# A change to a kernel

A Trainium2 kernel in Tile. Each change is traced through the code before it is run; then its result is given, and at the end why.

## The inputs

From the reference program:

~~~python
D_MODEL = 1024
BATCH = 1
SEQ = 1024
DEPTH = 2
GRID_W = 64
CTX_LEN = 256
N_HEADS = 4
HEAD_DIM = 64
V_DIM = 2 * HEAD_DIM
QK_WIDTH = N_HEADS * 2 * HEAD_DIM
ATTN_WIDTH = N_HEADS * V_DIM
SSM_WIDTH = D_MODEL // 4
SSM_P = 16
SSM_G = SSM_WIDTH // SSM_P
SSM_N = 64
FNET_WIDTH = D_MODEL // 4
FNET_G = 4
FNET_C = FNET_WIDTH // FNET_G
MIX_WIDTH = ATTN_WIDTH + SSM_WIDTH + FNET_WIDTH
IN_WIDTH = 2 * QK_WIDTH + ATTN_WIDTH + SSM_WIDTH + FNET_WIDTH
D_FF = 4 * D_MODEL
Q_BLOCK = 128
ROPE_BASE = 10000.0
EPS = 1e-6
kernel_name = 'hybrid_diffattn_s5_fnet_dit_block'
~~~

The reference program's inputs, by name, type and shape:

~~~text
x: float32 [1, 1024, 1024]
c: float32 [1, 1024]
ctx: float32 [1, 256, 1024]
c_ctx: float32 [1024]
w_mod: float32 [2, 1024, 6144]
b_mod: float32 [2, 6144]
g_norm1: float32 [2, 1024]
w_in: float32 [2, 1024, 2048]
g_qnorm: float32 [2, 64]
g_knorm: float32 [2, 64]
lam_q1: float32 [2, 64]
lam_k1: float32 [2, 64]
lam_q2: float32 [2, 64]
lam_k2: float32 [2, 64]
g_subln: float32 [2, 128]
ssm_a_re: float32 [2, 2, 16, 64]
ssm_a_im: float32 [2, 2, 16, 64]
ssm_log_dt: float32 [2, 2, 16]
ssm_b_re: float32 [2, 2, 16, 64, 16]
ssm_b_im: float32 [2, 2, 16, 64, 16]
ssm_c_re: float32 [2, 2, 16, 16, 64]
ssm_c_im: float32 [2, 2, 16, 16, 64]
ssm_d: float32 [2, 256]
w_glu: float32 [2, 256, 256]
b_glu: float32 [2, 256]
w_fnet: float32 [2, 4, 64, 64]
w_out: float32 [2, 1024, 1024]
g_norm2: float32 [2, 1024]
w_ff1: float32 [2, 1024, 4096]
w_ff2: float32 [2, 4096, 1024]
~~~

## The kernel

This version passes the check below. Parts that the changes do not touch are left out, as marked.

~~~python
import math
from itertools import chain
from contextlib import ExitStack, contextmanager, nullcontext
import numpy as np
import concourse.bacc as bacc
import concourse.bass as bass
import concourse.tile as tile
from concourse import mybir
from concourse.bass_utils import run_bass_kernel_spmd
from concourse.masks import make_identity
F32 = mybir.dt.float32
F32R = mybir.dt.float32r
BF16 = mybir.dt.bfloat16
I32 = mybir.dt.int32
AF = mybir.ActivationFunctionType
ALU = mybir.AluOpType
AX = mybir.AxisListType
DEPTH = 2
D = 1024
SEQ = 1024
CTX = 256
TOK = SEQ + CTX
NH = 4
DH = 64
SG = 16
SN = 64
SP = 16
NCH = TOK // 8
FF = 4096
EPS = 1e-6
KD = D // 128
GROUPS = ((0, 512), (512, 512), (1024, 256))
_INS = ('x', 'c', 'ctx', 'c_ctx', 'w_mod', 'b_mod', 'g_norm1', 'w_in', 'g_qnorm', 'g_knorm',
# ... lines 34 to 39 left out
    row = (t // 64).astype(np.float32)[..., None]
# ... lines 41 to 58 left out
class Block:
    def __init__(self, ctx, tc, io, out):
        self.tc, self.nc, self.io, self.out = tc, tc.nc, io, out
        self.pools = {}
        self.n = 0
        self.smtag = 'sm'
        ctx.enter_context(self.scope(cst=1, psm=1, s5=16, kv=4, w4=8, r2=3, t2=4))
        self.pools['pd'] = ctx.enter_context(tc.tile_pool(name='pd', bufs=1, space=bass.MemoryType.DRAM))
    @contextmanager
    def scope(self, psum=None, **bufs):
        old = dict(self.pools)
        with ExitStack() as ctx:
            for n, b in bufs.items():
                self.pools[n] = ctx.enter_context(self.tc.tile_pool(name=self.nm(n + '_'), bufs=b, reuse_waits='tile'))
            for n, b in (psum or {}).items():
                self.pools[n] = ctx.enter_context(self.tc.tile_pool(
                    name=self.nm(n + '_'), bufs=b, space=bass.MemoryType.PSUM, reuse_waits='tile'))
            yield
        self.pools = old
    def dense(self, f, **bufs):
        return self.scope(psum={'b': 8 - f, 'f': f}, **bufs)
    def nm(self, s):
        self.n += 1
        return f'{s}{self.n}'
    def tl(self, pool, shape, dt=F32):
        return self.pools[pool].tile(list(shape), dt, tag=pool, name=self.nm(pool + '_t'))
    def s5(self, shape, dt=F32):
        return self.tl('s5', shape, dt)
    def w4(self, shape, dt=F32):
        return self.tl('w4', shape, dt)
    def r2(self, shape=(128, 512), dt=F32):
        return self.tl('r2', shape, dt)
    def t2(self, shape=(128, 512), dt=F32):
        return self.tl('t2', shape, dt)
    def bg(self, shape, dt=F32):
        return self.tl('bg', shape, dt)
    def pb(self, shape=(128, 512)):
        return self.tl('b', shape)
    def pf(self, shape=(128, 512)):
        return self.tl('f' if 'f' in self.pools else 'b', shape)
    def psmall(self, shape, tag, bufs, dt=F32):
        return self.pools['psm'].tile(list(shape), dt, tag=tag, name=self.nm(tag), bufs=bufs)
    def sm(self, cols, dt=F32):
        return self.psmall([128, 32], self.smtag, 5, dt)[:, 0:cols]
    def c1(self, shape, name, dt=F32):
        return self.pools['cst'].tile(list(shape), dt, tag=name, name=self.nm(name))
    def dram(self, shape, name):
        return self.pools['pd'].tile(list(shape), F32, tag=name, name=name)
    def rsqrt(self, x, y, n):
        self.nc.gpsimd.tensor_tensor(y, x, self.mhalf[:, 0:n], ALU.pow)
    def exp_exact(self, out, x, n):
        v = self.nc.vector
        k, r, p = (self.sm(n) for _ in range(3))
        e = self.sm(n, I32)
        v.tensor_scalar(r, x, -87.0, 88.7, ALU.max, ALU.min)
        v.tensor_scalar(k, r, 1.4426950408889634, 12582912.0, ALU.mult, ALU.add)
        v.tensor_scalar(k, k, -12582912.0, None, ALU.add)
# ... lines 116 to 122 left out
    def cmul(self, eng, o, a, b, t):
        eng.tensor_tensor(t[0], a[0], b[0], ALU.mult)
        eng.tensor_tensor(t[1], a[1], b[1], ALU.mult)
        eng.tensor_tensor(t[2], a[0], b[1], ALU.mult)
        eng.tensor_tensor(t[3], a[1], b[0], ALU.mult)
        eng.tensor_tensor(o[0], t[0], t[1], ALU.subtract)
        eng.tensor_tensor(o[1], t[2], t[3], ALU.add)
    def split(self, raw, h, l, eng=None):
        self.nc.scalar.copy(h, raw)
        (eng or self.nc.vector).tensor_tensor(l, raw, h, ALU.subtract)
    def load_raw(self):
        nc, io = self.nc, self.io
        dma = nc.sync.dma_start
        scr = self.bg((128, 11, 32))
        ab = self.bg((32, 2, 128))
        rows = self.bg((128, 128))
        bm = self.bg((96, 128))
        small = []
        for j, n in enumerate(('ssm_a_re', 'ssm_a_im')):
            for l in range(2):
                small.append((ab[l * 16:l * 16 + 16, j].rearrange('g (d n) -> g d n', d=2), io[n][l].rearrange('d g n -> g d n')))
        for l in range(2):
            for d in range(2):
                small.append((scr[d * 64:d * 64 + 64, 2, l * 16:l * 16 + 16], io['ssm_log_dt'][l, d:d + 1].to_broadcast([64, 16])))
        small.append((rows[0:8], io['c'].rearrange('o (k p) -> (o k) p', p=128)))
        small.append((rows[8:16], io['c_ctx'].rearrange('(k p) -> k p', p=128)))
        o = 16
        for n, m in (('g_norm1', 16), ('g_norm2', 16), ('b_glu', 4)):
            small.append((rows[o:o + m], io[n].rearrange('l (k p) -> (l k) p', p=128)))
            o += m
        small.append((rows[52:54], io['g_subln']))
        small.append((bm, io['b_mod'].rearrange('l (k p) -> (l k) p', p=128)))
        xv = io['x'].rearrange('o (c i) d -> (o c) i d', i=8)
        cv = io['ctx'].rearrange('o (c i) d -> (o c) i d', i=8)
        raw = []
        for t in range(10):
# ... lines 159 to 165 left out
            for a, b in small[t * 2:t * 2 + 2]:
                dma(a, b)
        return raw, rows, bm, scr, ab
    def setup(self, rows, bm):
        nc, io = self.nc, self.io
        self.idn = self.c1([128, 128], 'idn')
# ... lines 172 to 176 left out
        th = self.bg((16, 128))
        nc.scalar.activation(th, rows[0:16], AF.Tanh, scale=0.5)
        nc.vector.scalar_tensor_tensor(rows[0:16], th, 1.0, rows[0:16], ALU.add, ALU.mult)
        p = self.pb((128, 54))
        nc.tensor.transpose(p, rows[0:54], self.idn[0:54, 0:54])
        self.vc = self.c1([128, 54], 'vc')
        nc.vector.tensor_copy(self.vc, p)
# ... lines 184 to 189 left out
        self.gsub = self.c1([128, 2], 'gsub')
        p = self.pb((128, 96))
        nc.tensor.transpose(p, bm, self.idn[0:96, 0:96])
        self.bmod = self.c1([128, 2, 48], 'bmod')
        nc.vector.tensor_copy(self.bmod, p.rearrange('p (l k) -> p l k', l=2))
        self.mod = [self.c1([128, 48, 2], f'mod{l}') for l in range(DEPTH)]
        self.am = [[self.c1([128, KD, 2], f'am{l}{j}') for j in range(2)] for l in range(DEPTH)]
        self.XD = self.dram([KD, 128, TOK], 'XD')
        self.MD = self.dram([KD, 128, TOK], 'MD')
        self.QD = self.dram([10, 2, 128, 512], 'QD')
        self.KD = self.dram([NH, 2, 128, TOK], 'KD')
        self.UF = self.dram([TOK, 512], 'UF')
        self.HD = self.dram([SG, SP, 8, NCH], 'HD')
        self.PD = [self.dram([8, 128, 2, 4, 128], f'PD{l}') for l in range(DEPTH)]
# ... lines 204 to 208 left out
    def lambdas(self):
        nc, io = self.nc, self.io
        lam = self.bg((128, 4, 2, 64))
        for j, n in enumerate(('lam_q1', 'lam_k1', 'lam_q2', 'lam_k2')):
            nc.sync.dma_start(lam[:, j].rearrange('p l d -> p (l d)'),
                              io[n].rearrange('(o l) d -> o (l d)', o=1).to_broadcast([128, 128]))
        pr = self.bg((128, 2, 2, 64))
        for j in range(2):
            nc.vector.tensor_tensor(pr[:, j], lam[:, 2 * j], lam[:, 2 * j + 1], ALU.mult)
        s = self.sm(4)
        nc.vector.reduce_sum(s.rearrange('p (j l) -> p j l', j=2), pr, axis=AX.X)
        e = self.sm(4)
        self.exp_exact(e, s, 4)
        self.nlam = self.c1([128, 2], 'nlam')
# ... lines 223 to 227 left out
    def xtiles(self):
        t = [self.tl('kv', [128, 2, TOK]) for _ in range(4)]
        return [t[k // 2][:, k % 2] for k in range(KD)]
    def load_x(self, raws):
        nc, io = self.nc, self.io
        X = self.xtiles()
        ssq = self.c1([128, 10], 'ssq0')
        rb = []
        for g, (s, w) in enumerate(GROUPS):
            nt = w // 128
            raw = raws[g * 4:g * 4 + nt]
            for t, r in enumerate(raw):
                jk = self.tl('qk', [128, D], BF16)
                nc.scalar.activation(jk, r, AF.Square, accum_out=ssq[:, g * 4 + t:g * 4 + t + 1])
            for k in range(KD):
                p = self.pb()
                for t in range(nt):
                    nc.tensor.transpose(p[:, t * 128:(t + 1) * 128], raw[t][:, k * 128:(k + 1) * 128], self.idn)
                if k % 2:
                    nc.vector.tensor_copy(X[k][:, s:s + w], p[:, :w])
                else:
                    nc.scalar.copy(X[k][:, s:s + w], p[:, :w])
        ms, rs = self.sm(10), self.sm(10)
        nc.vector.tensor_scalar(ms, ssq, 1.0 / D, EPS, ALU.mult, ALU.add)
        self.rsqrt(ms, rs, 10)
        for g, (s, w) in enumerate(GROUPS):
            rb.append(self.norm_rb(rs[:, g * 4:], w))
        return X, rb
    def mod_apply(self, l, j0, nb, pv):
# ... lines 257 to 262 left out
        for m, gn in ((1, self.gn1), (4, self.gn2)):
            lo, hi = max(j0, m * 8), min(j0 + nb, m * 8 + 8)
            if lo < hi:
                nc.vector.scalar_tensor_tensor(self.am[l][m // 4][:, lo - m * 8:hi - m * 8], self.mod[l][:, lo:hi, :], 1.0,
                                               gn[:, l, lo - m * 8:hi - m * 8].unsqueeze(2).to_broadcast([128, hi - lo, 2]),
                                               ALU.add, ALU.mult)
    def mod_first(self, l):
# ... lines 270 to 281 left out
        for b in range(2):
            ps = [self.pf((4, 512)) for _ in range(2)]
            for k in range(KD):
# ... lines 285 to 294 left out
                for j in range(2):
                    for e in range(2):
                        nc.tensor.matmul(ps[j], cs[:, k], w[e][:, j * 512:j * 512 + 512],
                                         start=(k == 0 and e == 0), stop=(k == KD - 1 and e == 1))
            pt = self.pb((128, 8, 4))
            for j in range(2):
                o = self.tl('qk', (4, 512))
# ... lines 302 to 305 left out
        return W0
    def mod_rest(self, l, blocks, wt, at, dve, n=512, gate=False):
        nc, io = self.nc, self.io
        nb = n // 128
        def reduce(b, acc):
            if gate:
                r = self.sm(8).rearrange('p (i v) -> p i v', v=2)
                for v in range(2):
                    p = self.pf((128, 4, 128))
                    for i in range(nb):
                        nc.tensor.transpose(p[:, i], acc[v][:, i * 128:i * 128 + 128], self.idn)
                    nc.vector.reduce_sum(r[:, :, v], p, axis=AX.X)
                self.mod_apply(l, b * nb, nb, r)
                return
            p = self.pf((128, nb, 2))
            for i in range(nb):
                for v in range(2):
                    nc.tensor.matmul(p[:, i, v:v + 1], acc[v][:, i * 128:i * 128 + 128], self.ones[:, 0:1],
                                     start=(i + v == 0), stop=(i + v == nb), skip_group_check=True)
            self.mod_apply(l, b * nb, nb, p)
        prev = None
        for b in blocks:
            if n < 512 and prev is not None:
                reduce(*prev)
                prev = None
            acc = [at([128, n]) for _ in range(2)]
            for k in range(KD):
                w = wt([128, n])[:, 0:n]
                with self.tc.issue_after(self.fetched.ins) if gate else nullcontext():
                    nc.sync.dma_start(w, io['w_mod'][l, k * 128:(k + 1) * 128, b * n:(b + 1) * n])
                for v in range(2):
# ... lines 337 to 347 left out
                if k % 2 == 1:
                    yield
                if prev is not None and k == 3:
                    reduce(*prev)
                    prev = None
# ... lines 353 to 356 left out
    def mod_pe(self, l, blocks):
        nc, io = self.nc, self.io
        bursts = [(b, hf) for b in blocks for hf in range(2)]
        def load(i):
            b, hf = bursts[i]
            ws = []
            for q in range(4):
                w = self.tl('t2' if i % 2 else ('r2', 'r2', 'r2', 'mw')[q], [128, 512])
                nc.sync.dma_start(w, io['w_mod'][l, (hf * 4 + q) * 128:(hf * 4 + q + 1) * 128, b * 512:b * 512 + 512])
                ws.append(w)
            return ws
        nxt = load(0)
        yield
        for i, (b, hf) in enumerate(bursts):
            ws = nxt
            if i + 1 < len(bursts):
                nxt = load(i + 1)
            if hf == 0:
                p = self.pb()
            for q in range(4):
                nc.tensor.matmul(p[q * 32:q * 32 + 32], self.cw[:, hf * 4 + q], ws[q], start=(hf == 0), stop=(hf == 1),
                                 skip_group_check=True)
            yield
            if hf:
                o = self.bg((128, 512))
                nc.scalar.copy(o, p)
                pt = self.pb((128, 4, 4, 32))
                for j in range(4):
                    nc.tensor.transpose(pt[:, j].rearrange('p q v -> p (q v)'), o[:, j * 128:j * 128 + 128], self.idn)
                r = self.sm(8).rearrange('p (j v) -> p j v', v=2)
                nc.vector.reduce_sum(r, pt[:, :, :, 0:2].rearrange('p j q v -> p j v q'), axis=AX.X)
                self.mod_apply(l, b * 4, 4, r)
                yield
    def norm_rb(self, rs, w):
        nc = self.nc
        dg = self.t2()
        for t in range(w // 128):
            nc.vector.tensor_scalar(dg[:, t * 128:(t + 1) * 128], self.idn, rs[:, t:t + 1], None, ALU.mult)
        rb = self.pb()
        nc.tensor.matmul(rb[:, :w], self.ones, dg[:, :w], start=True, stop=True)
        return rb
    def norm_stats(self, X, s, w):
# ... lines 399 to 401 left out
        for k in range(KD):
# ... lines 403 to 411 left out
            yield
        ps = self.pb((128, nt))
        for t in range(nt):
            nc.tensor.matmul(ps[:, t:t + 1], acc[0][:, t * 128:(t + 1) * 128], self.ones[:, 0:1],
                             start=(t == 0), stop=(t == nt - 1), skip_group_check=True)
        ms, rs = self.sm(nt), self.sm(nt)
        nc.vector.tensor_scalar(ms, ps, 1.0 / D, EPS, ALU.mult, ALU.add)
        self.rsqrt(ms, rs, nt)
        yield
        yield self.norm_rb(rs, w)
    def norm(self, X, H, L, s, w, A, B):
        for rb in self.norm_stats(X, s, w):
            yield
        self.norm_apply(X, H, L, s, w, rb[:, :w], A, B)
        yield
    def norm_apply(self, X, H, L, s, w, rb, A, B, shared=True):
        nc = self.nc
        v = 0 if s < SEQ else 1
        for k in range(KD):
            t = self.t2()
            nc.vector.scalar_tensor_tensor(t[:, :w], X[k][:, s:s + w], A[:, k, v:v + 1], rb, ALU.mult, ALU.mult)
            nc.scalar.activation(H[k][:, s:s + w], t[:, :w], AF.Identity, bias=B[:, k, v:v + 1])
            if shared and k in (1, 4):
                nc.scalar.activation(t[:, :w], t[:, :w], AF.Identity, bias=B[:, k, v:v + 1])
                nc.gpsimd.tensor_tensor(L[k][:, s:s + w], t[:, :w], H[k][:, s:s + w], ALU.subtract)
            else:
                nc.vector.scalar_tensor_tensor(L[k][:, s:s + w], t[:, :w], B[:, k, v:v + 1], H[k][:, s:s + w],
                                               ALU.add, ALU.subtract)
    def norm1(self, X, rb, between):
        with self.tc.high_priority():
            W0 = self.mod_first(0)
            H, L = self.pairs()
            chunks = ((0, 256), (256, 256), (512, 512), (1024, 256))
            for s, w in chunks[:1]:
                self.norm_apply(X, H, L, s, w, rb[0][:, s:s + w], self.am[0][0], self.mod[0][:, 0:8, :], False)
        for s, w in chunks[1:]:
            o = s % 512
            self.norm_apply(X, H, L, s, w, rb[s // 512][:, o:o + w], self.am[0][0], self.mod[0][:, 0:8, :], False)
            if s == 256:
                for _ in between:
                    pass
        return H, L, W0
    def pairs(self):
        t = [self.s5([128, TOK], F32R) for _ in range(2 * KD)]
        return t[0:4] + t[8:12], t[4:8] + t[12:16]
    def spill(self, X):
        for k in range(KD):
            self.nc.sync.dma_start(self.XD[k], X[k])
    def rope_tables(self, l):
# ... lines 461 to 464 left out
        self.gq, self.rope = [], []
        for j, n in enumerate(('g_qnorm', 'g_knorm')):
            g = self.c1([128, 64], f'g{j}')
            nc.sync.dma_start(g, io[n][l:l + 1, :].to_broadcast([128, 64]))
# ... lines 469 to 474 left out
            tb = self.tl('rt', [128, 2, 8, 64])
            for h, (a, w) in enumerate(((cs, g), (sn, gs))):
                w = w.rearrange('p (s d) -> p s d', s=2).unsqueeze(1).to_broadcast([128, 8, 2, 32])
                nc.vector.tensor_tensor(tb[:, h].rearrange('p t (s d) -> p t s d', s=2), a, w, ALU.mult)
            self.rope.append(tb)
    def qk_post(self, p, j, t, dst):
        nc = self.nc
        v = nc.vector
# ... lines 483 to 485 left out
        nc.scalar.activation(sq, p, AF.Square)
        ss, rs = self.sm(8), self.sm(8)
        v.reduce_sum(ss, sq, axis=AX.X)
        v.tensor_scalar(ss, ss, 1.0 / DH, EPS, ALU.mult, ALU.add)
        self.rsqrt(ss, rs, 8)
        if t < 8:
            tc, ts = (self.rope[j][:, h, t].unsqueeze(1).to_broadcast([128, 8, 64]) for h in range(2))
            v.tensor_tensor(dst, n, tc, ALU.mult)
            halves = [x.rearrange('p h (s d) -> p h s d', s=2) for x in (sq, n, ts)]
            v.tensor_tensor(halves[0], halves[1][:, :, ::-1], halves[2], ALU.mult)
            v.tensor_tensor(dst, dst, sq, ALU.add)
        else:
            v.tensor_tensor(dst, n, self.gq[j].unsqueeze(1).to_broadcast([128, 8, 64]), ALU.mult)
        v.tensor_tensor(dst, dst, rs.unsqueeze(2).to_broadcast([128, 8, 64]), ALU.mult)
    def stack(self, dst, x):
        nc = self.nc
        p = self.pb((128, 4, 128))
        for h in range(NH):
            nc.tensor.transpose(p[:, h], x[:, 2 * h:2 * h + 2].rearrange('p m d -> p (m d)'), self.idn)
        st = [self.t2((128, 4, 128), F32R) for _ in range(2)]
        self.split(p, *st)
        for e in range(2):
            nc.sync.dma_start(dst[e], st[e].bitcast(F32))
    def in_weights(self, l, j, ks=range(KD), eng=None):
        W = []
        for k in ks:
            r = self.r2()
            self.fetched = self.nc.sync.dma_start(r, self.io['w_in'][l, k * 128:(k + 1) * 128, j * 512:(j + 1) * 512])
            w = self.w4([128, 2, 512], F32R)
            self.split(r, w[:, 0], w[:, 1], eng)
            W.append(w)
        return W
    def in_proj(self, l, H, L, V, W0, pre):
# ... lines 519 to 521 left out
        for j in (3, 1, 0):
            W = W0 if j == 3 else self.in_weights(l, j)
            for t in range(10):
                if last and t >= 8 and j == 0:
                    continue
                if j == 3 and t and pre is not None:
                    next(pre, None)
                cols = 256 if (last and t >= 8 and j == 3) else 512
                ts = slice(t * 128, (t + 1) * 128)
                p = self.pb()
                n = 0
                for k in range(KD):
                    for a, b in ((H[k], 0), (L[k], 0), (H[k], 1)):
                        nc.tensor.matmul(p[:, :cols], a[:, ts], W[k][:, b, :cols], start=(n == 0), stop=(n == 23))
                        n += 1
                if j < 2:
                    q = self.tl('qk', (128, 8, 64))
                    self.qk_post(p.rearrange('p (h d) -> p h d', h=8), j, t, q)
                    late.append(([self.KD[:, e, :, ts].rearrange('h p c -> p h c') if j else
                                  self.QD[t, e].rearrange('p (h c) -> p h c', h=NH) for e in range(2)], q))
                else:
                    f = self.t2()
                    nc.scalar.copy(f[:, :cols], p[:, :cols])
                    if t < 8:
                        nc.sync.dma_start(self.UF[0:SEQ].rearrange('(p i) c -> i p c', i=8)[7 - t], f)
                    else:
                        for i4 in range(4):
                            r = SEQ + (15 - t - (t - 8) * 3 - i4) * 32
                            nc.sync.dma_start(self.UF[r:r + 32, 0:cols], f[i4 * 32:i4 * 32 + 32, :cols])
                if len(late) > 2:
                    self.stack(*late.pop(0))
                yield
        W = self.in_weights(l, 2)
        for half in range(2):
            for t in range(10):
                ts = slice(t * 128, (t + 1) * 128)
                p = self.pb()
                n = 0
                for k in range(4 * half, 4 * half + 4):
                    for a, b in ((H[k], 0), (L[k], 0), (H[k], 1)):
                        nc.tensor.matmul(p, a[:, ts], W[k][:, b], start=(n == 0), stop=(n == 11))
                        n += 1
                if half == 0:
                    if t % 5 == 0:
                        V.append(self.tl('kv', [128, 5, 512]))
                    nc.scalar.copy(V[t // 5][:, t % 5], p)
                else:
                    v = V[t // 5][:, t % 5]
                    nc.vector.tensor_tensor(v, v, p, ALU.add)
                if t % 2 and late:
                    self.stack(*late.pop(0))
                if t % 2:
                    yield
    def attention(self, l, V):
        nc = self.nc
        ST = []
        def load_k(h):
            ST.append([self.s5([128, TOK], F32R) for _ in range(2)])
            for m in range(2):
                for e in range(2):
                    nc.sync.dma_start(ST[h][m][e * 64:e * 64 + 64].bitcast(F32), self.KD[h, e, m * 64:m * 64 + 64])
        def load_q(t, pool='qs'):
            QS = [self.tl(pool, [128, 2, 4, 128], F32R) for _ in range(2)]
            for e in range(2):
                src = self.QD[t, e].rearrange('(m d) c -> d m c', m=2)
                for r in range(2):
                    dst = QS[e][r * 64:r * 64 + 64].rearrange('p m h c -> p m (h c)')
                    nc.sync.dma_start(dst.bitcast(F32), src)
            return QS
        def scores(h, t, QS, n):
            full = t < 8
            def product(dst, m, a, b):
                for e in range(2):
                    nc.tensor.matmul(dst, QS[e][:, m, h], ST[h][m][:, a:b], start=(e == 0), stop=(e == 1))
            C = self.pb((128, 2, CTX))
            for m in range(2):
                product(C[:, m], m, SEQ, TOK)
            mx = self.psmall([128, 2, 2], 'mx', 4)
            sm = self.psmall([128, 2, 2], 'es', 5)
            nc.vector.tensor_reduce(mx[:, :, 0], C, AX.X, ALU.max, negate=True)
            PR = [E[m][n % 4] for m in range(2)]
            for m in range(2):
                if full:
                    S = self.tl('s', [128, SEQ])
                    for a in (0, 512):
                        product(S[:, a:a + 512], m, a, a + 512)
                    nc.vector.tensor_reduce(mx[:, m, 1:2], S, AX.X, ALU.max, negate=True)
                    nc.vector.tensor_tensor(mx[:, m, 0:1], mx[:, m, 0:1], mx[:, m, 1:2], ALU.min)
                    nc.scalar.activation(PR[m][:, 0:SEQ], S, AF.Exp, bias=mx[:, m, 0:1], accum_out=sm[:, m, 1:2])
                nc.scalar.activation(PR[m][:, SEQ:TOK], C[:, m], AF.Exp, bias=mx[:, m, 0:1], accum_out=sm[:, m, 0:1])
            if full:
                nc.vector.tensor_tensor(sm[:, :, 0], sm[:, :, 0], sm[:, :, 1], ALU.add)
            return PR, sm
        def combine(h, t, PR, sm):
            k0 = 0 if t < 8 else SEQ
            r = self.psmall([128, 2], 'rr', 4)
            nc.vector.reciprocal(r, sm[:, :, 0])
            nc.vector.scalar_tensor_tensor(r[:, 1:2], sm[:, 0, 0:1], r[:, 1:2], self.nlam[:, l:l + 1], ALU.mult, ALU.mult)
            k1 = TOK - (512 if l else 0)
            nc.vector.scalar_tensor_tensor(PR[0][:, k0:k1], PR[1][:, k0:k1], r[:, 1:2], PR[0][:, k0:k1], ALU.mult, ALU.add)
            if k1 < TOK:
                nc.gpsimd.tensor_scalar(PR[1][:, k1:], PR[1][:, k1:], r[:, 1:2], None, ALU.mult)
                nc.gpsimd.tensor_tensor(PR[0][:, k1:], PR[0][:, k1:], PR[1][:, k1:], ALU.add)
            return PR[0], r[:, 0:1]
        def values(h, t, PR, r0, AX4, ssq, n):
            WT = WTS[n % 2]
            full = t < 8
            po = self.pb((128, 384))
            o = po[:, 256:384]
            for s, w in ((SEQ, CTX), (0, 512), (512, 512))[:3 if full else 1]:
                p = po[:, 0:256] if s == SEQ else self.pb()
                for c in range(0, w, 128):
                    nc.tensor.transpose(p[:, c:c + 128], PR[:, s + c:s + c + 128], self.idn)
                nc.scalar.copy(WT[:, s:s + w], p[:, :w])
            ks = (8, 9, 0, 1, 2, 3, 4, 5, 6, 7)[:10 if full else 2]
            for c, kt in enumerate(ks):
                nc.tensor.matmul(o, WT[:, kt * 128:(kt + 1) * 128], V[kt // 5][:, kt % 5, h * 128:(h + 1) * 128],
                                 start=(c == 0), stop=(c == len(ks) - 1))
            nc.vector.tensor_scalar(AX4[:, h], o, r0, None, ALU.mult)
            jk = self.tl('jk', [128, 128])
            nc.scalar.activation(jk, AX4[:, h], AF.Square, accum_out=ssq[:, h:h + 1])
            if h == NH - 1:
                ms, rs = self.sm(4), self.sm(4)
                nc.vector.tensor_scalar(ms, ssq, 1.0 / 128, EPS, ALU.mult, ALU.add)
                self.rsqrt(ms, rs, 4)
                nc.gpsimd.tensor_tensor(AX4, AX4, rs.unsqueeze(2).to_broadcast([128, NH, 128]), ALU.mult)
        def finish(t, AX4, pool='ot'):
            p = self.pb((128, 4, 128))
            for a in range(NH):
                nc.tensor.transpose(p[:, a], AX4[:, a], self.idn)
            OT = self.tl(pool, [128, 4, 128])
            nc.scalar.activation(OT, p, AF.Copy, scale=self.gsub[:, l:l + 1])
            nc.sync.dma_start(self.MD[0:NH, :, t * 128:(t + 1) * 128].rearrange('h p c -> p h c'), OT)
        pend, done = [], []
# ... lines 656 to 660 left out
        E = [[self.s5([128, TOK]) for _ in range(4)] for _ in range(2)]
        ww = self.tl('kv', [128, 2, TOK])
        WTS = [ww[:, i] for i in range(2)]
        for i, t in enumerate(order):
            QS = nxt
# ... lines 666 to 669 left out
            for h in range(NH):
                old = pend.pop(0) if len(pend) > 2 else None
                if old is not None:
                    w = combine(*old[:4])
                pend.append((h, t, *scores(h, t, QS, i * NH + h), AX4, ssq, i * NH + h))
                if old is not None:
                    values(*old[:2], *w, *old[4:])
                if h == 2 and len(done) > 1:
                    finish(*done.pop(0))
                yield
            done.append((t, AX4))
# ... lines 681 to 685 left out
    def ssm_setup(self, scr, raw):
        nc, io = self.nc, self.io
        v = nc.vector
        N = 32
# ... lines 690 to 707 left out
        kr = self.bg([128, 2, 9, N])
        for j, (q, o) in enumerate(((0.25, math.pi / 2), (0.0, 0.0))):
            k, r = kr[:, 0], kr[:, 1]
            v.tensor_scalar(k, ang, 1 / (2 * math.pi), q, ALU.mult, ALU.add)
# ... lines 712 to 716 left out
            v.tensor_scalar(r, r, o, 3.1415925, ALU.add, ALU.min)
            v.tensor_scalar(r, r, -3.1415925, None, ALU.max)
            nc.scalar.activation(cs[:, j], r, AF.Sin)
        e = nc.vector
        PW = self.bg([128, 9, 2, N])
# ... lines 722 to 726 left out
        for a in (1, 2, 4):
            tm = [pw[:, i, 0:a] for i in range(4)]
            src = PW[:, 1:1 + a]
            mul = [PW[:, a, j].unsqueeze(1).to_broadcast([128, a, N]) for j in range(2)]
            dst = PW[:, 1 + a:1 + 2 * a]
            self.cmul(e, (dst[:, :, 0], dst[:, :, 1]), (src[:, :, 0], src[:, :, 1]), mul, tm)
        den, nr, t0, t1 = (scr[:, 7 + i] for i in range(4))
        ab = (PW[:, 1, 0], PW[:, 1, 1])
# ... lines 735 to 739 left out
        e.tensor_scalar(nr, ab[0], -1.0, None, ALU.add)
        for j, (a, b, op) in enumerate(((nr, ab[1], ALU.add), (ab[1], nr, ALU.subtract))):
            e.tensor_tensor(t0, a, ar, ALU.mult)
            e.tensor_tensor(t1, b, ai, ALU.mult)
# ... lines 744 to 749 left out
        for l in range(2):
            ls = slice(l * 16, l * 16 + 16)
            PT = self.bg([128, 2, 8, 2, SG])
            for a in range(2):
# ... lines 754 to 757 left out
        WT = self.tl('pt', [128, 26, 2, N])
# ... lines 759 to 763 left out
        for i, o, n, k in ((0, 2, 2, 1), (0, 4, 4, 2), (0, 8, 4, 3), (4, 12, 4, 3), (16, 18, 2, 5), (16, 20, 4, 6), (16, 24, 2, 7)):
            tm = [pw[:, j, 0:n] for j in range(4)]
            mul = [cs[:, j, k + 1].unsqueeze(1).to_broadcast([128, n, N]) for j in range(2)]
            src, dst = WT[:, i:i + n], WT[:, o:o + n]
            self.cmul(e, (dst[:, :, 0], dst[:, :, 1]), (src[:, :, 0], src[:, :, 1]), mul, tm)
        for l in range(2):
            for b in (0, 4):
                WS = self.tl('pu', [128, 4, 52, 2])
                nc.scalar.copy(WS, WT[:, :, :, l * 16 + b * 2:l * 16 + b * 2 + 8].rearrange('p k j (b g) -> p b (k j) g', g=2))
                nc.sync.dma_start(self.WD[l][b:b + 4].rearrange('b p k j g -> p b (k j g)'), WS.rearrange('p b k g -> p b (k g)'))
    def ssm_weights(self, l, dma):
        nc, io = self.nc, self.io
        v = nc.vector
        if l == 0:
# ... lines 778 to 782 left out
            v.tensor_copy(self.Dd, p)
        ls = slice(l * 16, l * 16 + 16)
        bb = self.bg((128, 2, SG, SP))
        for j, n in enumerate(('ssm_b_re', 'ssm_b_im')):
            for d in range(2):
                dma.dma_start(bb[d * 64:d * 64 + 64, j], io[n][l, d].rearrange('g n p -> n g p'))
        tb = [self.bg([128, 2, SG, SP]) for _ in range(2)]
        BB = self.bg([128, 2, SG, SP])
# ... lines 791 to 793 left out
        CC = self.bg([128, 2, SG, SP])
        for j, n in enumerate(('ssm_c_re', 'ssm_c_im')):
            for b in range(2):
                r = self.bg((128, 2, 64))
# ... lines 798 to 802 left out
    def ssm_params(self, l, eng, eng2):
        nc = self.nc
        PT = self.tl('pt', [128, 2, 8, 2, SG])
        nc.sync.dma_start(PT, self.TD[l])
        lo, hi = slice(0, 64), slice(64, 128)
        small = 'bh' if 'bh' in self.pools else 'bg'
        def products(b):
            gs = slice(b * 2, b * 2 + 2)
            sh = [128, 2, 8, SP]
            BW = self.tl('bw', [128, 264])
            BC = BW[:, 0:160].rearrange('p (e g q) -> p e g q', e=5, g=2)
            WT = BW[:, 160:264].rearrange('p (k j g) -> p j g k', k=26, j=2)
# ... lines 815 to 821 left out
            BV = self.bg([128, 2, 2, 128])
            R = self.bg([128, 2, 2, 128])
            oo = ([BV[:, j] for j in range(2)], [R[:, :, j] for j in range(2)])
            for h, (a, c, dst) in enumerate(((pv, bb, oo[0]), (pr, cc, oo[1]))):
                o = [d.rearrange('p g (i q) -> p g i q', q=SP) for d in dst]
                for i, op in enumerate((ALU.subtract, ALU.add)):
                    en = nc.vector if l == 0 and h == 1 and b % 2 == 0 else eng
                    en.tensor_tensor(tm[0], a[0], c[i], ALU.mult)
                    en.tensor_tensor(tm[1], a[1], c[1 - i], ALU.mult)
                    en.tensor_tensor(o[i], tm[0], tm[1], op)
            (nc.vector if l == 0 and b % 2 == 0 else eng).tensor_scalar(R[:, :, 1], R[:, :, 1], -1.0, None, ALU.mult)
            eng.tensor_scalar(BC[:, 4], BC[:, 3], -1.0, None, ALU.mult)
            return BC, WT, BV, R
        def kernels(b, BC, WT, BV, R):
            g0 = b * 2
            VT = self.tl(small, [128, 2, 2, 128])
# ... lines 838 to 842 left out
            KF = self.tl(small, [16, 2, 15 * SP])
# ... lines 844 to 861 left out
        def twists(b, BC, WT, BV, R):
            TB = self.tl(small, [128, 2, 2, NCH])
# ... lines 864 to 884 left out
        for b in range(9):
            cur = products(b) if b < 8 else None
            if prev is not None:
                kernels(b - 1, *prev)
                twists(b - 1, *prev)
            prev = cur
            yield
    def ssm(self, l):
        nc, io = self.nc, self.io
        last = l == DEPTH - 1
        c0 = 32 if last else 0
        work = self.tl('kv', [128, 2, 8, NCH])
        HH = work[:, 0]
        ut = self.tl('kv', [128, 2560])
        U = ut[:, 0:2048].rearrange('c (j f) -> c j f', j=8)
        for h in range(2):
            nc.sync.dma_start(U[:, :, h * 128:h * 128 + 128],
                              self.UF[0:SEQ, h * 128:h * 128 + 128].rearrange('(c j) f -> c j f', j=8))
        def x1(i, part=128):
            return work[0:part, 1, 2 * i:2 * i + 2]
        def load(b):
            PA = self.tl('pa', [128, 2, 5, 128])
            nc.sync.dma_start(PA[:, :, 1:5], self.PD[l][b])
            kw = self.KW[l][b]
            for g in range(2):
                w = kw[:, g, 0:128]
                w = bass.AP(w.tensor, w.offset, [(SP, 8), *w.ap])
                nc.sync.dma_start(PA[:, g, 0], w)
            CS = self.bg([128, 2, 2, NCH])
            nc.sync.dma_start(CS, self.CD[l][b])
            return PA, CS
        def states(b, PA, CS):
            g0 = b * 2
            uc = ut[0:32, 2304:2560].rearrange('c (j f) -> c j f', j=8)
            nc.sync.dma_start(uc, self.UF[SEQ:TOK, g0 * 16:g0 * 16 + 32].rearrange('(j c) f -> c j f', c=32))
            UC = x1(2, 32)[:, :, 0:128]
            UM = ut[:, 2048:2304].rearrange('c (g f) -> c g f', g=2)
            for dst, src in ((UC, uc), (UM, U[:, :, g0 * 16:g0 * 16 + 32])):
                for g in range(2):
                    nc.scalar.copy(dst[:, g].rearrange('c (j q) -> c j q', j=8), src[:, :, g * 16:g * 16 + 16])
            p = self.pf((128, 2, NCH))
            for g in range(2):
                nc.tensor.transpose(p[:, g, 0:32], UC[:, g], self.idn[0:32, 0:32])
                nc.tensor.transpose(p[:, g, 32:160], UM[:, g], self.idn)
            UT = x1(b % 2)
            nc.scalar.copy(UT, p)
            VS = self.bg([128, 2, 2, NCH])
            for g in range(2):
                p = self.pf((128, 2, NCH))
                for j in range(2):
                    nc.tensor.matmul(p[:, j], PA[:, g, 1 + j], UT[:, g], start=True, stop=True)
                nc.scalar.copy(VS[0:64, :, g], p[0:64])
                nc.scalar.copy(VS[64:128, :, g, 0:32], p[64:128, :, 0:32][:, :, ::-1])
# ... lines 938 to 951 left out
            S = VS
            nc.vector.memset(S[0:64, :, :, 0:1], 0.0)
            nc.vector.memset(S[64:128, :, :, 31:32], 0.0)
            for j, op in enumerate((ALU.subtract, ALU.add)):
                a, c = T1[:, j], T2[:, 1 - j]
                nc.vector.tensor_tensor(S[0:64, j, :, 1:160], a[0:64, :, 0:159], c[0:64, :, 0:159], op)
                if not last:
                    nc.vector.tensor_tensor(S[64:128, j, :, 0:31], a[64:128, :, 0:31][:, :, ::-1],
                                            c[64:128, :, 0:31][:, :, ::-1], op)
# ... lines 961 to 963 left out
        def readout(b, PA, UT, S):
            g0 = b * 2
            y = self.pf((128, 2, NCH))
            for g in range(2):
                nc.tensor.matmul(y[:, g, c0:], PA[:, g, 0], UT[:, g, c0:], start=True, stop=False)
                nc.tensor.matmul(y[:, g, c0:], PA[:, g, 3], S[:, 0, g, c0:], start=False, stop=False)
                nc.tensor.matmul(y[:, g, c0:], PA[:, g, 4], S[:, 1, g, c0:], start=False, stop=True)
            yv = y[:, :, c0:]
            sq, y4 = (x1(2 + i)[:, :, c0:] for i in range(2))
# ... lines 973 to 984 left out
        for b in range(9):
            cur = (b, states(b, *nxt)) if b < 8 else None
            yield
            if prev is not None:
                readout(prev[0], *prev[1])
            if b < 7:
# ... lines 991 to 994 left out
    def glu(self, l):
# ... lines 996 to 1004 left out
        for o in range(2):
            for (s, w) in GROUPS[:2 if last else 3]:
                hv = [hT[k][:, s // 128:s // 128 + 4, 32:160] if s < SEQ else hT[k][:, :, 0:32] for k in range(2)]
                sh = (128, 4, 128) if s < SEQ else (128, 8, 32)
                z = self.pb(sh)
                for k in range(2):
                    nc.tensor.matmul(z, wg[:, k, o * 128:o * 128 + 128], hv[k], start=(k == 0), stop=(k == 1))
                th = self.w4(sh)
                nc.scalar.activation(th, z, AF.Tanh, bias=self.bgl[:, l, o:o + 1])
                nc.vector.scalar_tensor_tensor(th, th, 1.0, hv[o], ALU.add, ALU.mult)
                nc.sync.dma_start(self.MD[4 + o][:, s:s + w], th.rearrange('p a b -> p (a b)'))
            yield
    def fnet(self, l):
# ... lines 1018 to 1027 left out
        for hf in range(2):
            for s in range(2):
                nc.tensor.matmul(p[:, hf, s], d64[:, s], wb[:, hf], start=True, stop=True)
        BD = self.tl('fb', [128, 2, 256])
        nc.vector.tensor_copy(BD.rearrange('p h c -> p (h c)'), p.rearrange('p h s c -> p (h s c)'))
        MM = self.tl('kv', [128, 2, TOK])
        M = [MM[:, b] for b in range(2)]
        v = nc.vector
        fx = self.UF[0:SEQ, 256:512].rearrange('(h q p) c -> q p h c', h=2, q=4)
        ps = [[self.pf() for _ in range(2)] for _ in range(2)]
        yield
# ... lines 1039 to 1050 left out
        for hf in range(2):
            X = [self.bg([128, 512]) for _ in range(2)]
            for e in range(2):
                nc.scalar.copy(X[e], ps[hf][e])
            P, Q = self.pf((128, 2, 256)), self.pf((128, 2, 256))
            for e in range(2):
                nc.tensor.matmul(P[:, e], BD[:, hf, 0:128], X[e][:, 0:256], start=True, stop=True)
            for e in range(2):
                nc.tensor.matmul(Q[:, e], BD[:, hf, 128:256], X[e][:, 256:512], start=True, stop=True)
            nc.tensor.matmul(Q[:, 0, 0:1], BD[:, hf, 0:128], X[0][:, 256:257], start=True, stop=True, skip_group_check=True)
            pc = self.bg([128, 2, 256])
            nc.scalar.copy(pc, P)
            dst = M[hf][:, 0:SEQ].rearrange('c (i e p) -> c e p i', i=4, e=2)
            pv, qv = (a.rearrange('c e (p i) -> c e p i', i=4) for a in (pc, Q))
            for e in range(2):
                v.tensor_tensor(dst[:, e, 0:64], pv[:, e], qv[:, e], ALU.add)
            v.tensor_tensor(dst[:, 1, 64:128], pv[:, 1, ::-1, ::-1], qv[:, 1, ::-1, ::-1], ALU.subtract)
            v.tensor_tensor(dst[:, 0, 64:128, 1:4], pv[:, 0, ::-1, 3:0:-1], qv[:, 0, ::-1, 3:0:-1], ALU.subtract)
            v.tensor_tensor(dst[:, 0, 65:128, 0], pv[:, 0, 63:0:-1, 0], qv[:, 0, 63:0:-1, 0], ALU.subtract)
            nc.scalar.copy(M[hf][:, 0:1], pc[:, 0, 0:1])
            nc.scalar.copy(M[hf][:, 64:65], Q[:, 0, 0:1])
            yield
        if not last:
            tc_ = self.tl('ft', [128, 2, 512])
            nc.sync.dma_start(tc_, io['k_dftc'])
            f = self.bg([128, 2, 256])
            nc.sync.dma_start(f, self.UF[SEQ:TOK, 256:512].rearrange('(e p) c -> p e c', e=2))
            for hf in range(2):
                p = self.pf()
                for e in range(2):
                    nc.tensor.matmul(p, f[:, e, hf * 128:hf * 128 + 128], tc_[:, e], start=(e == 0), stop=(e == 1))
                X = self.bg([128, 512])
                nc.scalar.copy(X, p)
                p = self.pf((128, 256))
                for e in range(2):
                    nc.tensor.matmul(p, BD[:, hf, e * 128:e * 128 + 128], X[:, e * 256:e * 256 + 256],
                                     start=(e == 0), stop=(e == 1))
                nc.scalar.copy(M[hf][:, SEQ:TOK], p)
            yield
        n = SEQ if last else TOK
        for hf in range(2):
            nc.sync.dma_start(self.MD[6 + hf][:, 0:n], M[hf][:, 0:n])
    def out_proj(self, l, fill):
        nc, io = self.nc, self.io
        groups = GROUPS if l < DEPTH - 1 else ((0, 512), (512, 256), (768, 256))
        X = self.xtiles()
        H, L = self.pairs()
        wo = io['w_out'][l].rearrange('(k p) c -> p k c', p=128)
        def mix(g):
            s, w = groups[g]
            for k in range(KD):
                r = self.r2()
                nc.sync.dma_start(r[:, :w], self.MD[k][:, s:s + w])
                self.split(r[:, :w], H[k][:, s:s + w], L[k][:, s:s + w])
        def weights(c):
            W = [self.tl('w4' if c < 4 else 'wo', [128, KD, 128], F32R) for _ in range(2)]
            for a in range(2):
                r = self.r2((128, 4, 128))
                nc.sync.dma_start(r, wo[:, a * 4:a * 4 + 4, c * 128:(c + 1) * 128])
                self.split(r, W[0][:, a * 4:a * 4 + 4], W[1][:, a * 4:a * 4 + 4])
            return W
        W = {0: weights(0)}
        mix(0)
        norms = []
        for g, (s, w) in enumerate(groups):
            v = 0 if s < SEQ else 1
            norms.append(self.norm(X, H, L, s, w, self.am[l][1], self.mod[l][:, 24:32, :]))
            for c in range(KD):
                if g == 0 and c + 1 < KD:
                    W[c + 1] = weights(c + 1)
                if g < 2 and c == 5:
                    mix(g + 1)
                xs = X[c][:, s:s + w]
                nc.sync.dma_start(xs, self.XD[c][:, s:s + w])
                p = self.pb()
                n = 0
                for k in range(KD):
# ... lines 1128 to 1130 left out
                nc.vector.scalar_tensor_tensor(xs, p[:, :w], self.mod[l][:, 16 + c, v:v + 1], xs, ALU.mult, ALU.add)
                if g == 0 and c == 1:
                    self.rest()
                if g or c > 4:
                    self.step(fill)
                next(norms[g])
# ... lines 1137 to 1139 left out
    def ffn(self, l, X, H, L, pre, fill, tail):
# ... lines 1141 to 1145 left out
        def up(f):
            W = [self.w4([128, KD, 128], F32R) for _ in range(2)]
            for a in range(2):
                r = self.r2((128, 4, 128))
                self.fetched = nc.sync.dma_start(r, w1[:, a * 4:a * 4 + 4, f * 128:(f + 1) * 128])
                self.split(r, W[0][:, a * 4:a * 4 + 4], W[1][:, a * 4:a * 4 + 4])
            return W
        def first(W, hid, g):
            s, w = GROUPS[g]
            p = self.pb()
            q = 0
            for k in range(KD):
                for a, b in ((0, H), (0, L), (1, H)):
                    nc.tensor.matmul(p[:, :w], W[a][:, k], b[k][:, s:s + w], start=(q == 0), stop=(q == 23))
                    q += 1
            t = self.t2()
            nc.scalar.activation(t[:, :w], p[:, :w], AF.Relu)
            nc.vector.tensor_tensor(t[:, :w], p[:, :w], t[:, :w], ALU.mult)
            self.split(t[:, :w], hid[0][:, s:s + w], hid[1][:, s:s + w])
        def down(f):
            W = [self.w4([128, D], F32R) for _ in range(2)]
            for a in range(2):
                r = self.r2()
                nc.sync.dma_start(r, w2[f * 128:(f + 1) * 128, a * 512:(a + 1) * 512])
                self.split(r, W[0][:, a * 512:(a + 1) * 512], W[1][:, a * 512:(a + 1) * 512])
            return W
        def second(parts, c, g):
            s, w = GROUPS[g]
            cs = slice(c * 128, (c + 1) * 128)
            p = self.pb()
            n = 3 * len(parts)
            for q in range(n):
                hid, W = parts[q // 3]
                a, b = ((0, 0), (0, 1), (1, 0))[q % 3]
                nc.tensor.matmul(p[:, :w], W[a][:, cs], hid[b][:, s:s + w], start=(q == 0), stop=(q == n - 1))
            xs = X[c][:, s:s + w]
            nc.vector.scalar_tensor_tensor(xs, p[:, :w], self.mod[l][:, 40 + c, g // 2:g // 2 + 1], xs, ALU.mult, ALU.add)
# ... lines 1183 to 1223 left out
        for _ in range(8):
# ... lines 1225 to 1239 left out
    def store_part(self, X, o, i, a, copy):
        p = self.pb()
        for k in range(4):
            self.nc.tensor.transpose(p[:, k * 128:(k + 1) * 128], X[a * 4 + k][:, i * 128:(i + 1) * 128], self.idn)
        copy(o[:, a * 512:(a + 1) * 512], p)
# ... lines 1245 to 1266 left out
    def step(self, gen, n=1):
        old, self.smtag = self.smtag, 'smf'
        for _ in range(n):
            next(gen, None)
        self.smtag = old
    def mixers(self, l):
        if l == 0:
            with self.scope(pt=1, bh=2, bw=3):
                yield from self.ssm_params(0, self.nc.gpsimd, self.nc.vector)
        with self.scope(fb=1, ft=2):
            yield from self.fnet(l)
        with self.scope(pa=2):
            yield from self.ssm(l)
    def early(self, l):
        with self.scope(bg=3, ac=4):
            yield from self.mod_rest(l, range(12), self.bg, lambda z: self.tl('ac', z), lambda b, v: True, gate=True)
        with self.scope(bg=4, bw=1, pt=1):
            self.ssm_weights(l, self.nc.sync)
            yield
            yield from self.ssm_params(l, self.nc.gpsimd, self.nc.gpsimd)
    def run(self):
        W0 = [None] * DEPTH
        tail = None
        for l in range(DEPTH):
            with self.dense(4, bg=7, qk=3, rope=1, rt=2):
# ... lines 1292 to 1306 left out
                V = []
# ... lines 1308 to 1329 left out
def kernel(**inputs):
# ... lines 1331 to 1334 left out
    io = {n: nc.dram_tensor(f'in_{n}_dram', list(a.shape), F32, kind='ExternalInput').ap() for n, a in arrays.items()}
    shape = list(arrays['x'].shape)
    out = nc.dram_tensor('out_0_dram', shape, F32, kind='ExternalOutput').ap()
# ... lines 1338 to 1344 left out
~~~

## The check

Each version is built for the chip and then run in the instruction-level simulator with its race detector on. The run must end, and the outputs must be finite and agree with the reference within bounds. A version can fail by a data race, a semaphore race, a deadlock, NaN or inf, wrong values, a read of memory that it has not written, or a refusal by the build. The simulator fills memory that was never written with NaN and refuses most reads of bytes that still belong to an earlier tile. Tile gives a tile its slot at its first write; tiles of one tag take their slots in the order in which the code first writes them, while other ready work may be reordered; a deadlock over slots is found when the kernel is built. The race detector takes semaphore waits and drains, with what follows from them, as order. Queue order serves between TensorE's matmuls and transposes, except in the row-tile case below; on another engine it does not order a compute instruction's write after an earlier compute instruction's read, whatever the distance. It also counts as data races, when nothing orders them, two engines on one PSUM bank and 32-partition quadrant, reads included; two matmuls from different row tiles of one tiling mode into one bank and quadrant; and two Pool instructions in which different Q7 cores both read or both write the same 16 partitions, the cores being counted from each operand's start partition. A wait on an engine's compute instruction covers its earlier compute instructions. Most reads of SBUF or PSUM bytes last written under another tensor's name are refused, padding included.

## Change 1, to the kernel above

~~~diff
--- before.py
+++ after.py
@@ -577,9 +577,12 @@
         ST = []
         def load_k(h):
             ST.append([self.s5([128, TOK], F32R) for _ in range(2)])
-            for m in range(2):
-                for e in range(2):
-                    nc.sync.dma_start(ST[h][m][e * 64:e * 64 + 64].bitcast(F32), self.KD[h, e, m * 64:m * 64 + 64])
+            for e in range(2):
+                src = self.KD[h, e].rearrange('(m d) c -> d m c', m=2)
+                for r in range(2):
+                    nc.sync.dma_start(ST[h][e][r * 64:r * 64 + 64, 0:SEQ].rearrange('d (m c) -> d m c', m=2).bitcast(F32),
+                                      src[:, :, r * 512:r * 512 + 512])
+                nc.sync.dma_start(ST[h][e][:, SEQ:TOK].bitcast(F32), self.KD[h, e, :, SEQ:TOK])
         def load_q(t, pool='qs'):
             QS = [self.tl(pool, [128, 2, 4, 128], F32R) for _ in range(2)]
             for e in range(2):
@@ -590,24 +593,42 @@
             return QS
         def scores(h, t, QS, n):
             full = t < 8
-            def product(dst, m, a, b):
-                for e in range(2):
-                    nc.tensor.matmul(dst, QS[e][:, m, h], ST[h][m][:, a:b], start=(e == 0), stop=(e == 1))
-            C = self.pb((128, 2, CTX))
-            for m in range(2):
-                product(C[:, m], m, SEQ, TOK)
+            if full:
+                C = self.pb((128, 2, CTX))
+                S = [self.tl('s', [128, SEQ]) for _ in range(2)]
+            else:
+                C = self.tl('s', [128, SEQ]).rearrange('p (m c) -> p m c', m=2)[:, :, 0:CTX]
+            def product(r, m, q):
+                rows = slice(r * 64, r * 64 + 64)
+                if m == 2:
+                    m, a, w, dst = r, SEQ, CTX, C[:, r]
+                else:
+                    a, w, dst = m * 512, 512, S[m][:, r * 512:r * 512 + 512]
+                e, f = ((0, 0), (1, 0), (0, 1))[q]
+                return nc.tensor.matmul(dst, QS[e][rows, m, h], ST[h][f][rows, a:a + w], start=(q == 0), stop=(q == 2))
+            if full:
+                work = [[(r, m, q) for m in ms for q in range(3)] for r, ms in enumerate(((2, 0, 1), (0, 2, 1)))]
+            else:
+                work = [[(r, 2, q) for q in range(3)] for r in range(2)]
+            at = [0, 0]
+            first = True
+            while work[0] or work[1]:
+                r = 0 if work[0] and (not work[1] or at[0] <= at[1]) else 1
+                x = work[r].pop(0)
+                at[r] += 288 if x[1] == 2 else 544
+                ins = product(*x)
+                if not first:
+                    self.tc.keep_in_program_order(ins)
+                first = False
             mx = self.psmall([128, 2, 2], 'mx', 4)
             sm = self.psmall([128, 2, 2], 'es', 5)
             nc.vector.tensor_reduce(mx[:, :, 0], C, AX.X, ALU.max, negate=True)
             PR = [E[m][n % 4] for m in range(2)]
             for m in range(2):
                 if full:
-                    S = self.tl('s', [128, SEQ])
-                    for a in (0, 512):
-                        product(S[:, a:a + 512], m, a, a + 512)
-                    nc.vector.tensor_reduce(mx[:, m, 1:2], S, AX.X, ALU.max, negate=True)
+                    nc.vector.tensor_reduce(mx[:, m, 1:2], S[m], AX.X, ALU.max, negate=True)
                     nc.vector.tensor_tensor(mx[:, m, 0:1], mx[:, m, 0:1], mx[:, m, 1:2], ALU.min)
-                    nc.scalar.activation(PR[m][:, 0:SEQ], S, AF.Exp, bias=mx[:, m, 0:1], accum_out=sm[:, m, 1:2])
+                    nc.scalar.activation(PR[m][:, 0:SEQ], S[m], AF.Exp, bias=mx[:, m, 0:1], accum_out=sm[:, m, 1:2])
                 nc.scalar.activation(PR[m][:, SEQ:TOK], C[:, m], AF.Exp, bias=mx[:, m, 0:1], accum_out=sm[:, m, 0:1])
             if full:
                 nc.vector.tensor_tensor(sm[:, :, 0], sm[:, :, 0], sm[:, :, 1], ALU.add)
~~~

### Trace

1. The diff, hunk by hunk.
- Hunk 1, `load_k`: still two `s5` tiles [128, TOK] F32R per head. The second index of `ST` now means the split part e, not the map m. Six DMAs per head read `KD[h, e]` in place of four.
- Hunk 2, `scores`, allocation: for `full`, `C` stays one `pb` tile (128, 2, 256), and both `S` tiles of tag `s` are taken up front. For context tiles `C` becomes a view of one `s` tile.
- Hunk 2, `product`: the contraction drops from 128 to 64 partitions (`rows`), with three matmuls per group. A merge loop interleaves r = 0 and r = 1 and calls `keep_in_program_order`.
- Hunk 2, tail: `S` becomes `S[m]` in the reduce and the Exp.

2. Does `load_k` write every byte that `product` reads? `src` is [64 d, 2 m, 1280].
- For r = 0, partitions 0:64, columns m·512 + c receive map m, tokens c.
- For r = 1, partitions 64:128 receive map m, tokens 512 + c.
- The last DMA fills columns 1024:1280 on all 128 partitions in the (m d) order of `KD`, so partitions r·64.. hold map r of the context keys.

All 128 × 1280 elements of each tile are written under the tile's own name. The partition dim stays first on the SBUF side, and dtypes match through `bitcast(F32)`. No unwritten read arises here.

3. Are the products right? `load_q` puts the same `src` on both partition halves, so `QS[e][rows, m, h]` is part e of map m for either r.
- Latent keys: `ST[h][f][rows, m*512:m*512+512]` is map m, tokens r·512.., and `dst = S[m][:, r*512:r*512+512]` is the same token range.
- Context keys: `m = r`, so Q map r meets K map r and lands in `C[:, r]`.
- The pairs (0,0), (1,0), (0,1) give hi·hi + lo·hi + hi·lo. The old code, with hi and lo of K stacked over 128 partitions, also had lo·lo. That term is second order in the split residual, and `in_proj` uses the same three pairs.

Both operands start at partition 0 or both at 64, so each matmul is a 64-row tile at row 0 or row 64. The mapping holds.

4. PSUM banks. A bank is 2 KiB per partition, 512 fp32.
- Full `C`: 2 × 256 × 4 B = 2048 B, one bank. `C[:, 0]` is bytes 0..1023 and `C[:, 1]` bytes 1024..2047 of that same bank.
- `S[m]`: 1024 × 4 B = 4096 B, two banks. r = 0 writes the first, r = 1 the second.
- Context `C`: the rearrange gives 512 columns per m, so `C[:, 0]` sits in the first bank and `C[:, 1]` in the second.

Every output has 128 partitions (the query columns of `QS`), so all four quadrants are written.

5. The merge loop for a full tile, with `work[0]` over maps (2, 0, 1) and `work[1]` over (0, 2, 1). `at` is given after each issue.
- 1: r0 C0 q0, [288, 0]. 2: r1 S0 q0, [288, 544].
- 3: r0 C0 q1, [576, 544]. 4: r1 S0 q1, [576, 1088].
- 5: r0 C0 q2, [864, 1088]. 6: r0 S0 q0, [1408, 1088].
- 7: r1 S0 q2, [1408, 1632]. 8: r0 S0 q1, [1952, 1632].
- 9: r1 C1 q0, [1952, 1920]. 10: r1 C1 q1, [1952, 2208].
- 11: r0 S0 q2, [2496, 2208]. 12: r1 C1 q2, [2496, 2496].
- 13 to 18: S1, alternating r0 and r1, ending at [4128, 4128].

The count is 18, nine per row tile, as the lists require.

6. Does a `start` clear another open group's bits? The Trainium skill, page "PSUM — Partial Sum Buffer", states that a first matmul clears the written-bits of its whole bank on the quadrants it writes, leaving the data. The group on `C[:, 0]` ends at issue 5, and the group on `C[:, 1]` starts at issue 9. Issue 9 clears bits over finished data that nothing accumulates onto again. Each `S` bank holds one group. Accumulation is sound in issue order.

7. Do two row tiles write one bank with nothing between them? Issues 1, 3 and 5 write the bank of `C` from row tile 0:64. Issues 9, 10 and 12 write the same bank and the same quadrants from row tile 64:128. Both are 64-row, 128-column matmuls, hence one tiling mode.
- The same skill page states that different row tiles may not access one bank at the same time, that software has to synchronise them, and that two such writes into one bank and quadrant raise the collision error.
- What lies between 5 and 9: issues 6, 7 and 8, all TensorE matmuls, and `self.tc.keep_in_program_order(ins)`. The body of that call is not printed; the printed lines attach no semaphore wait or drain to it, and its name promises issue order only.
- Queue order does not serve across row tiles in the check, and Tile gives two TensorE instructions in one bank queue order only. The two halves of `C` are disjoint bytes, and no data dependency asks for a wait.
- Could a wait on another engine carry the order? Issue 9 needs `QS[0]`, `ST[h][0]` and the slot of `C`. These come from DMAs and from readers of the slot's earlier tile, none of which follows issue 5. Issues 6 to 8 write `S[0]`, whose slot was already obtained at issue 2. The first reader of `C`, `tensor_reduce(mx[:, :, 0], C, ...)`, takes both halves and comes after issue 12.

Nothing orders issue 5 before issue 9. The spacing by the weights 288 and 544 is distance, not order. This is a bank conflict between row tiles in every full call of `scores`.

8. The other banks. Neighbouring issues such as 6 and 7 come from different row tiles but hit different banks of `S[0]`. For a context tile the order is r0, r1, r0, r1, r0, r1 over two banks of one `s` tile. On slot reuse, the half written by r is again the bank r of the slot, and the new tile waits on the VectorE and ScalarE readers of the old one, which waited on its matmuls. These close.

9. Slots of tag `s`. `S[0]` is first written at issue 2 and `S[1]` at issue 13, after all writes of `S[0]` (last at 11) and of `C` (last at 12). The readers of `S[0]` need only `C`, `S[0]`, `mx`, `sm` and `E`. Even with one slot `S[1]` would wait for a release that does not depend on it. The line that sets the number of `s` buffers is left out, but no cycle forms in the printed code. No pool grows, and the largest `s` tile is still [128, SEQ].

10. Reads after the matmuls. The reduce over context `C` reads columns 0:256 and 512:768, exactly those written. Each instruction has one PSUM tensor input. ScalarE's Exp on `C[:, m]` depends on `mx`, which follows VectorE's reduce of `C`, so the two engines are ordered on that bank.

11. Weighing. Layout, values, accumulation bits and slots all close. The remaining fault is step 7, which does not depend on the schedule: the two halves of the one-bank `C` are written from row tiles 0 and 64 with only queue order between them. The list `order` is left out, but eight full tiles occur in each layer. A refusal at build over the 64-row F32R operands, or a wait added by the unseen call, is possible but not shown by any printed line. The forecast is a data race on the bank of `C`, at the first full call of `scores`.

Verdict before the run: it fails with a data race (chance of passing: 27 in 100).

### Result

The version failed with a data race.

~~~text
PsumBankConflict: PSUM bank conflict (core 0): PE WRITE(b_t775_3923) and the earlier PE WRITE(b_t775_3923) both use PSUM bank 4, partitions 0-31, and nothing orders them: the earlier instruction is PE instruction #1482 and engine PE is only synchronized with PE instructions through #1462. PSUM collision: two Tensor Engine matmuls from different row tiles (stationary operands at SBUF partitions 0 and 64, tiling mode 64x128) write the same PSUM bank quadrant (partitions 0-127 and 0-127) without ordering. The PE array runs different row tiles of one tiling mode concurrently; on trn2 this is NRT error 1004 (PSUM_COLLISION) at 4 or more fp32 columns per matmul and silently wrong sums at 1-2 columns.
Prior Instruction I-3930 :  PE Matmult wait:S[DMAHW3_49]>=608 out=[dt.float32@b_t775_3923_set:[[512, 128], [1, 256]]] in=[dt.float32r@s5_t753_3869_set+1024:[[1280, 64], [1, 256]], dt.float32r@w4_t754_3876_set:[[1024, 64], [1, 128]]] start_tensor_calc=False stop_tensor_calc=True tile_size=(64, 128) tile_position=(0, 0) 
Current Instruction I-3934 :  PE Matmult out=[dt.float32@b_t775_3923_set+256:[[512, 128], [1, 256]]] in=[dt.float32r@s5_t752_3868_set+82944:[[1280, 64], [1, 256]], dt.float32r@w4_t754_3876_set+66048:[[1024, 64], [1, 128]]] start_tensor_calc=True stop_tensor_calc=False tile_size=(64, 128) tile_position=(64, 0) 
~~~

## Trying a fix

Step 7 found it. I-3930 is issue 5, closing C[:, 0] at position (0, 0); I-3934 is issue 9, opening C[:, 1] at +256 and (64, 0), both in b_t775, bank 4. PE is synchronized only through #1462, short of #1482. Each row tile needs its own pb tile.

~~~diff
--- before.py
+++ after.py
@@ -595,12 +595,13 @@
             full = t < 8
             if full:
-                C = self.pb((128, 2, CTX))
+                C = [self.pb((128, CTX)) for _ in range(2)]
                 S = [self.tl('s', [128, SEQ]) for _ in range(2)]
             else:
-                C = self.tl('s', [128, SEQ]).rearrange('p (m c) -> p m c', m=2)[:, :, 0:CTX]
+                c = self.tl('s', [128, SEQ])
+                C = [c[:, m * 512:m * 512 + CTX] for m in range(2)]
             def product(r, m, q):
                 rows = slice(r * 64, r * 64 + 64)
                 if m == 2:
-                    m, a, w, dst = r, SEQ, CTX, C[:, r]
+                    m, a, w, dst = r, SEQ, CTX, C[r]
                 else:
                     a, w, dst = m * 512, 512, S[m][:, r * 512:r * 512 + 512]
@@ -623,5 +624,6 @@
             mx = self.psmall([128, 2, 2], 'mx', 4)
             sm = self.psmall([128, 2, 2], 'es', 5)
-            nc.vector.tensor_reduce(mx[:, :, 0], C, AX.X, ALU.max, negate=True)
+            for m in range(2):
+                nc.vector.tensor_reduce(mx[:, m, 0:1], C[m], AX.X, ALU.max, negate=True)
             PR = [E[m][n % 4] for m in range(2)]
             for m in range(2):
@@ -630,5 +632,5 @@
                     nc.vector.tensor_tensor(mx[:, m, 0:1], mx[:, m, 0:1], mx[:, m, 1:2], ALU.min)
                     nc.scalar.activation(PR[m][:, 0:SEQ], S[m], AF.Exp, bias=mx[:, m, 0:1], accum_out=sm[:, m, 1:2])
-                nc.scalar.activation(PR[m][:, SEQ:TOK], C[:, m], AF.Exp, bias=mx[:, m, 0:1], accum_out=sm[:, m, 0:1])
+                nc.scalar.activation(PR[m][:, SEQ:TOK], C[m], AF.Exp, bias=mx[:, m, 0:1], accum_out=sm[:, m, 0:1])
             if full:
                 nc.vector.tensor_tensor(sm[:, :, 0], sm[:, :, 0], sm[:, :, 1], ALU.add)
~~~

Two live pb tiles occupy separate banks, so row tiles 0 and 64 never share one. PSUM pools do not grow. Full scores now needs two b slots, but values already holds po while taking another pb, so that peak existed; writes of C need no later release of b. Context tiles keep their two banks. Slot reuse waits for readers of the old tile. The remaining risk is a slot cycle through the unseen ordering helper or a later, hidden fault. Chance of passing: 80 in 100.

The patched version passed the check.

The run confirms that no race, deadlock or wrong value is left in the check; the patched version was not run on a chip. The patch cures the fault and keeps the 64-row products and the merge loop. It gives up one more `b` slot per full call and splits one reduce in two. "Each row tile needs its own pb tile" is too strong: separate banks of one tile, as the context `C` has, or a semaphore wait between the groups would also serve. No hunk was tested alone.

## Why change 1 failed

The rule comes from the message and agrees with the Trainium skill, page "PSUM — Partial Sum Buffer": different row tiles must not access one bank at once, and software has to synchronise them. The kernel before the change had the same one-bank `C`, protected by 128-row matmuls, for which queue order serves.

On a chip (not run), an overlap would raise error 1004; whether the two overlap with three 512-column matmuls between them is not settled.

The trace in hindsight. Step 7 decided it, on the bank count of step 4 and the issue order of step 5, and all three hold.

The result settles both doubts of step 11: the build accepts the 64-row F32R operands, and `keep_in_program_order` put no wait on I-3934. The call was a full one with h = 0; that it was the first full call is likely.

Step 7 rested on the unprinted body of `keep_in_program_order`, and step 11 on the left-out `order`. Step 9 argued from a single slot, so it did not need the left-out buffer count of tag `s`. The trace named no second fault, and the patched version, which keeps the merge loop and both early `S` tiles, showed none.

To carry over. When a change cuts a matmul's contraction into row tiles, here of 64 rows at partitions 0 and 64, work out the PSUM bank and quadrants of every output and check that no quadrant of a bank is written from two row tiles without a semaphore wait or a drain that orders the writes. Disjoint columns, program order and a few matmuls of distance do not count as order in the check.
